# A change to a kernel

A Trainium2 kernel in raw Bass. Each change is traced through the code before it is run; then its result is given, and at the end why.

## The inputs

From the reference program:

~~~python
D_MODEL = 1024
BATCH = 1
SEQ = 512
DEPTH = 2
GRID_W = 64
CTX_LEN = 256
EPS = 1e-6
A_HEADS = 4
A_QK_DIM = 64
A_V_DIM = 2 * A_QK_DIM
B_HEADS = 8
B_HEAD_DIM = 64
A_Q_W = A_HEADS * 2 * A_QK_DIM
A_V_W = A_HEADS * A_V_DIM
B_W = B_HEADS * B_HEAD_DIM
ATTN_SPLITS = [A_Q_W, 2 * A_Q_W, 2 * A_Q_W + A_V_W, 2 * A_Q_W + A_V_W + B_W, 2 * A_Q_W + A_V_W + 2 * B_W]
ATTN_IN_W = 2 * A_Q_W + A_V_W + 3 * B_W
ATTN_OUT_W = A_V_W + B_W
Q_BLOCK = 128
NA_ROWS = 8
NA_COLS = 16
ROPE_BASE = 10000.0
CHUNK = 128
C_GROUPS = 8
C_WIDTH = D_MODEL
C_GROUP_W = C_WIDTH // C_GROUPS
PEER_HEADS = 8
N_KEYS = 128
N_EXPERTS = N_KEYS * N_KEYS
PEER_KEY_DIM = 256
PEER_HALF = PEER_KEY_DIM // 2
PEER_TOPK = 16
PEER_BLOCK = 128
N_ATTN_LAYERS = (DEPTH + 1) // 2
N_CHUNK_LAYERS = DEPTH // 2
kernel_name = "hybrid_diffattn_natten_chunkgmlp_peer_prefix"
_drawn_inputs = setup_inputs
def setup_inputs(seed: int = 0) -> dict:
    key = jax.random.key(seed)
    ks = jax.random.split(key, 26)
    D = D_MODEL
    La, Lc = N_ATTN_LAYERS, N_CHUNK_LAYERS
    def nrm(k, shape, s):
        return jax.random.normal(k, shape, jnp.float32) * s
    return {
        "x": nrm(ks[0], (BATCH, SEQ, D), 1.0),
        "c": nrm(ks[1], (BATCH, D), 1.0),
        "ctx": nrm(ks[2], (BATCH, CTX_LEN, D), 1.0),
        "c_ctx": nrm(ks[3], (D,), 1.0),
        "w_mod": nrm(ks[4], (DEPTH, D, 6 * D), D ** -0.5),
        "b_mod": nrm(ks[5], (DEPTH, 6 * D), 0.02),
        "attn_w_in": nrm(ks[6], (La, D, ATTN_IN_W), D ** -0.5),
        "attn_w_out": nrm(ks[7], (La, ATTN_OUT_W, D), ATTN_OUT_W ** -0.5),
        "lambda_q1": nrm(ks[8], (La, A_QK_DIM), 0.1),
        "lambda_k1": nrm(ks[9], (La, A_QK_DIM), 0.1),
        "lambda_q2": nrm(ks[10], (La, A_QK_DIM), 0.1),
        "lambda_k2": nrm(ks[11], (La, A_QK_DIM), 0.1),
        "subln_g": 1.0 + nrm(ks[12], (La, A_V_DIM), 0.05),
        "na_rpb": nrm(ks[13], (La, B_HEADS, 2 * NA_ROWS - 1, 2 * NA_COLS - 1), 0.5),
        "chunk_w_in": nrm(ks[14], (Lc, D, 2 * C_WIDTH), D ** -0.5),
        "chunk_b_in": nrm(ks[15], (Lc, 2 * C_WIDTH), 0.02),
        "chunk_ln_g": 1.0 + nrm(ks[16], (Lc, C_WIDTH), 0.05),
        "chunk_ln_b": nrm(ks[17], (Lc, C_WIDTH), 0.02),
        "chunk_w_s": nrm(ks[18], (Lc, C_GROUPS, CHUNK, CHUNK), CHUNK ** -0.5),
        "chunk_b_s": 1.0 + nrm(ks[19], (Lc, C_GROUPS, CHUNK), 0.05),
        "chunk_w_out": nrm(ks[20], (Lc, C_WIDTH, D), C_WIDTH ** -0.5),
        "peer_w_query": nrm(ks[21], (DEPTH, D, PEER_HEADS * PEER_KEY_DIM), D ** -0.5),
        "peer_sub_keys": nrm(ks[22], (DEPTH, PEER_HEADS, 2, N_KEYS, PEER_HALF), PEER_HALF ** -0.5),
        "peer_u": nrm(ks[23], (DEPTH, N_EXPERTS, D), D ** -0.5),
        "peer_v": nrm(ks[24], (DEPTH, N_EXPERTS, D), PEER_HEADS ** -0.5),
        "final_norm_g": 1.0 + nrm(ks[25], (D,), 0.05),
    }
def setup_inputs(seed=0):
    import zlib
    import numpy as np
    out = dict(_drawn_inputs(seed))
    spreads = {}
    factors = {'lambda_k1': 5.891, 'lambda_q2': 6.397, 'chunk_b_in': 3.39, 'chunk_ln_b': 4.607}
    for name, (base, spread) in spreads.items():
        noise = np.random.default_rng([zlib.crc32(name.encode()), seed]).standard_normal(out[name].shape)
        drawn = base * np.exp(spread * noise) if base else spread * noise
        out[name] = jnp.asarray(drawn.astype(out[name].dtype))
    for name, factor in factors.items():
        out[name] = (out[name] * factor).astype(out[name].dtype)
    return out
~~~

## The kernel

This version passes the check below. Parts that the changes do not touch are left out, as marked.

~~~python
import math
from contextlib import ExitStack
import numpy as np
import concourse.bass as bass
from concourse import mybir
F32 = mybir.dt.float32
F32R = mybir.dt.float32r
BF16 = mybir.dt.bfloat16
F16 = mybir.dt.float16
U32 = mybir.dt.uint32
ACT = mybir.ActivationFunctionType
ALU = mybir.AluOpType
AX = mybir.AxisListType.X
P = 128
D = 1024
KT = D // P
T = 512
TT = T // P
TC = 256
TK = T + TC
KK = TK // P
CW = 512
# ... lines 23 to 25 left out
HA, HB, DH = 4, 8, 64
QK_SCALE = DH ** -0.5
LAM_INIT = 0.8 - 0.6 * math.exp(-0.3 * 0)
EPS = 1e-6
PH, NKEY, TOPK = 8, 128, 16
HP = 2 * PH
NE = NKEY * NKEY
DEPTH = 2
NEG = -3.0e38
# ... lines 35 to 37 left out
NT = NE // P
NG = NKEY // 2
TD = T - P
ROUTE = (1, 2, 3, 0)
REST_AT = 13
# ... lines 43 to 54 stand in the diff
NVROW = 4
NVRAW = 5
FULL, SHORT = 4, 4
NCAND = FULL * TOPK + (TOPK - FULL) * SHORT
BASE = 17408
def at_least(eng, sem, value):
    if isinstance(value, int) and value <= 0:
        return
    eng.wait_ge(sem, value)
class Chain:
    def __init__(self, eng, sem, start=0):
        self.eng, self.sem, self.n = eng, sem, start
# ... lines 67 to 70 left out
def backbone(nc, a, out):
    with ExitStack() as ctx:
        def sb(name, kib, shape, dt=F32):
            return nc.alloc_sbuf_tensor_at(name, shape, dt, offset=BASE + int(kib * 1024))
        def sem(name):
            return ctx.enter_context(nc.semaphore(name))
# ... lines 77 to 79 left out
        ident = sb("ident", 17.25, [P, P])
        iota = sb("iota", 17.75, [P, P])
# ... lines 82 to 89 left out
        iota8 = sb("iota8", 22.75, [P, NKEY // TOPK])
        carrier = sb("carrier", 22.6875, [P, 1])
        iota16 = sb("iota16", 22.125, [P, TOPK])
# ... lines 93 to 161 left out
        qhi_first = [[sb(f"qhi{layer}_{n}", at, [P, KT, P], F32R) for n, at in enumerate(places)]
                     for layer, places in enumerate(((112, 116, 96), (112, 116, 104)))]
        qhi_ring = [sb(f"qhi{n}", at, [P, KT, P], F32R) for n, at in enumerate((96, 100, 104, 28, 32, 36))]
        rdiag = sb("rdiag", 108, [P, TT, P])
        vrow = [sb(f"vrow{n}", at, [P, D]) for n, at in enumerate((60, 64, 68, 182))]
        acc = sb("acc", 74, [P, D])
        eidx = sb("eidx", 187.5, [P, NPK], U32)
        aidx = sb("aidx", 188, [P, NPK], U32)
# ... lines 170 to 176 stand in the diff
        ohi = sb("ohi", 56, [P, KT, T], F32R)
        olo = sb("olo", 24, [P, KT, T], F32R)
# ... lines 179 to 181 left out
        ylo = sb("ylo", 88, [P, KT, T], F32R)
        mixhi = [[sb(f"mixhi{part}_{n}", at, [P, CW], F32R) for n, at in enumerate(places)]
# ... lines 184 to 189 stand in the diff
        topi = sb("topi", 181, [P, PH, 2, TOPK], U32)
        candv = sb("candv", 182, [P, PH, TOPK])
        candi = sb("candi", 182.5, [P, PH, TOPK], U32)
        shifted = sb("shifted", 183, [P, 2, PH, TOPK], U32)
        rank = sb("rank", 184, [P, 2, PH, TOPK])
        zsum = sb("zsum", 185, [P, 2, PH])
        key1 = sb("key1", 185.5, [P, PH, TOPK])
        pick = [sb(f"pick{r}", 187.5 + 2 * r, [P, 4, PH, TOPK]) for r in range(TT)]
        Vraw = [sb(f"Vraw{n}", at, [P, D]) for n, at in enumerate((108, 112, 84, 196, 200))]
        Vhi = [sb(f"Vhi{n}", at, [P, D], F32R) for n, at in enumerate((116, 120, 88))]
        Vlo = [sb(f"Vlo{n}", at, [P, D], F32R) for n, at in enumerate((124, 128, 92))]
        act = [sb(f"act{n}", at, [P, TD]) for n, at in enumerate((132, 80, 82, 72))]
        Gin = [sb(f"Gin{n}", at, [P, TD]) for n, at in enumerate((186, 204, 96, 97.5))]
# ... lines 203 to 209 stand in the diff
        ps = ctx.enter_context(nc.psum_tensor("ps", [P, 8, T], F32))
        def scores_of(u):
            b = 3 * (u % 2)
            return ps[:, b:b + 3, :].rearrange("p b n -> p (b n)").rearrange("p (m k) -> p m k", m=2)
        turned = ps[:, 6, :]
        o_bank = ps[:, 7, 0:P]
        osums = ps[:, 7, P:P + HA * TT]
# ... lines 217 to 228 left out
        slot_of, landed_by, before = [], [], []
        taken = [[] for _ in range(RING + 1)]
        for n, (kind, layer, c) in enumerate(chunks):
# ... lines 232 to 239 left out
        IN_BANKS = 6
# ... lines 241 to 250 left out
        def columns(c, f, x, xl):
            lo = ring_lo[slot_of[W_IN + c]]
            cols = slice(f * P, (f + 1) * P)
# ... lines 254 to 257 left out
        def tokens(c, x, xl, tt):
            lo = ring_lo[slot_of[W_IN + c]]
            cols = slice(tt * P, (tt + 1) * P)
# ... lines 261 to 264 left out
        for c, (name, dst) in enumerate((("rope", qaT), ("rope", kaT), ("v", va), ("copy", qbT), ("copy", kbT),
                                         ("v", vb))):
            if name == "v":
                for tt in range(KK):
                    x, xl, at = (xinhi, xinlo, tt) if tt < TT else (xchi, xclo, tt - TT)
# ... lines 270 to 356 left out
        pick_ready = sem("pick_ready")
        bias_used = sem("bias_used")
        bank_shared = sem("bank_shared")
        H_step = sem("H_step")
# ... lines 361 to 366 stand in the diff
        vrow_in = [sem(f"vrow_in{n}") for n in range(NVROW)]
        acc_done = sem("acc_done")
# ... lines 369 to 385 left out
        G_in = [sem(f"G_in{n}") for n in range(4)]
# ... lines 387 to 461 left out
        def query_bank(n):
            return ps[:, (2, 3, 1, 0)[n] if n < 4 else 2 + n % 2, :]
        R_BANK = 6
        def pair_of(m):
# ... lines 466 to 471 stand in the diff
            return 0 if m < SUM_AT else min(NPK, ((m - SUM_AT + 1) * NPK + NT - SUM_AT - 4) // (NT - SUM_AT - 3))
        n_mixer = [KT, 2 * KT]
        n_peer = [KT, 2 * KT]
        def chunk_used(n):
            kind, layer, c = chunks[n]
            if kind == "attn_in":
# ... lines 478 to 487 left out
        def _(sp):
# ... lines 489 to 491 left out
            sp.dma_start(ident[:, :], a["ident"]).then_inc(consts_in, 16)
            def load_chunk(n):
                if before[n] is not None:
                    sp.wait_ge(*chunk_used(before[n]))
                kind, layer, c = chunks[n]
# ... lines 497 to 522 left out
            for dst, name in ((cosT, "cosT"), (sinT, "sinT"), (rot, "rot"), (lamin, "lam"), (sublg, "subln_g"),
                              (iota, "iota"), (iota16, "iota16"), (iota8, "iota8"),
                              (fing, "final_g"), (bu, "bu"), (mask, "mask"), (ones_row, "ones_row")):
                sp.dma_start(dst[tuple(slice(None) for _ in dst.shape)], a[name]).then_inc(tab_in, 16)
            events = [(KT * (c - 1), 1, c) for c in range(2, NIN)]
            events += [(PART_AT[mbefore[m]], 0, m) for m in range(SOON, PARTS * NCH)]
            for _, what, n in sorted(events):
                (load_chunk if what else load_mod_part)(n)
# ... lines 531 to 539 stand in the diff
                else:
                    sp.wait_ge(bias_used, h - 1)
                sp.dma_start(btab[h % 2][:, :, :, :], a["btab"][2 * h:2 * h + 2].rearrange("h p s k -> p h s k")
                             ).then_inc(bias_in[h % 2], 16)
                if h == 1:
                    sp.wait_ge(zeros_ready, 1)
                    for n in range(NZERO):
# ... lines 547 to 553 left out
            def load_V(layer, m):
# ... lines 555 to 562 left out
                else:
                    sp.wait_ge(pick_ready, (layer + 1) * TT)
                sp.dma_start(Vraw[m % NVRAW][:, :], a["V"][layer, m // 2, m % 2]).then_inc(V_in[m % NVRAW], 16)
            def load_act(layer, m):
                if m >= 4:
                    sp.wait_ge(H_ready, layer * NT + m - 3)
                elif m == 0:
                    sp.wait_ge(pick_ready, (layer + 1) * TT)
# ... lines 571 to 573 left out
                sp.dma_start(act[m % 4][:, :], act_dram[layer][m, :, P:T]).then_inc(act_in[m % 4], 16)
            def load_gates(layer, m):
                if m >= 4:
# ... lines 577 to 583 stand in the diff
                        sp.wait_ge(up_mm, layer * NT + 2 * (pair - 2))
                    sp.dma_start(Uraw[pair % 3][:, :, :], a["UT"][layer, pair]).then_inc(U_in[pair % 3], 16)
                for pair in range(3):
                    load_U(pair)
                for m in range(NT):
                    if m % 2 == 0 and 2 <= m < NT - 4:
# ... lines 590 to 601 stand in the diff
                    load_act(layer, m)
                load_gates(layer, 2)
# ... lines 604 to 633 left out
        def _(act_e):
# ... lines 635 to 676 left out
            def row_to_sbuf(n):
                act_e.wait_ge(row_mm, n + 1)
                nc.scalar.copy(modrow[:, n, :], ps[0:2, n, :]).then_inc(row_out, 1)
# ... lines 680 to 716 left out
            def probsT_out(u, n):
# ... lines 718 to 721 left out
                nc.scalar.copy(ATbuf[u % 2][:, b0 * P:b1 * P], turned[:, 0:(b1 - b0) * P]).then_inc(probsT_ready, 1)
# ... lines 723 to 764 left out
            def split_query(layer, n):
                w = W_Q[layer] + n // 4
                slot, cols = query_tile(layer, n)
# ... lines 768 to 773 left out
                nc.scalar.copy(qhi_of(layer, n)[:, :, :], ring[slot][:, :, cols]).then_inc(U_hi, 1)
# ... lines 775 to 777 left out
            def peer_route(layer):
# ... lines 779 to 783 left out
                def split_U(m):
                    slot, cols = pair_of(m)
# ... lines 786 to 791 left out
                    nc.scalar.copy(Uhi[(HP + m) % 3][:, :, :], Uraw[slot][:, :, cols]).then_inc(U_hi, 1)
# ... lines 793 to 805 left out
                def gelu(m):
                    i = layer * NT + m
# ... lines 808 to 813 stand in the diff
                for m in range(NT):
                    if 1 <= m < NT - 2:
# ... lines 816 to 818 left out
                        store_act(m - 1)
                    if m in EXP_AT:
# ... lines 821 to 826 stand in the diff
                        split_V(layer, 1)
                store_act(NT - 1)
# ... lines 829 to 876 left out
        def _(pe):
            def chunk_landed(n):
                pe.wait_ge(w_in[slot_of[n]], landed_by[n])
            def modulation(i):
# ... lines 881 to 883 left out
                for j in range(4):
                    col = (4 * i + j) * 2
                    mm = nc.tensor.matmul(ps[:, 7, col:col + 1], macc[:, i % 2, j * P:(j + 1) * P],
                                          ones[:, 0:1], start=True, stop=True)
                mm.then_inc(mod_mm, 1)
            def modulation_rows(n):
# ... lines 890 to 896 left out
                mm.then_inc(row_mm, 1)
            def modulation_columns(n):
# ... lines 899 to 903 left out
                mm.then_inc(mod_mm, 1)
# ... lines 905 to 1037 left out
            def mix_products(g, ready, count, tile, sem, bias=None, after=None):
                for k in range(KT):
                    pe.wait_ge(mix_split, g * KT + k + 1)
                    pe.wait_ge(ready, count + k + 1)
                    for j in range(4):
# ... lines 1043 to 1046 left out
                        if k == KT - 1:
                            if bias is not None:
                                mm = bias(g, bank)
                            mm.then_inc(sem, 1)
                    if k < KT - 1:
                        mm.then_inc(mix_used, 1)
                    if after is not None:
                        after(k)
            def weights_still(hi, lo):
                def tile(g, k, j):
                    cols = slice(j * P, j * P + P)
# ... lines 1058 to 1067 left out
            def v_bias(g, bank):
                cols = slice((g - 2) * CW, (g - 1) * CW)
# ... lines 1070 to 1072 left out
            def peer_route(layer):
                def key_scores(n):
# ... lines 1075 to 1077 left out
                    for r in range(TT):
                        mm = nc.tensor.matmul(ps[:, 4 + n % 2, r * P:(r + 1) * P], qT[n % 2][:, r * P:(r + 1) * P],
                                              keysT[:, n, :], start=True, stop=True)
                    mm.then_inc(score_done, 1)
                def query(n, k):
                    slot, cols = query_tile(layer, n)
                    hi, lo = qhi_of(layer, n)[:, k, :], ring_lo[slot][:, k, cols]
                    for j, (w, x) in enumerate(((hi, xhi), (hi, xlo), (lo, xhi))):
                        mm = nc.tensor.matmul(query_bank(n), w, x[:, k, :],
# ... lines 1087 to 1089 left out
                for k in range(KT):
                    pe.wait_ge(x_split, 2 * layer * KT + k + 1)
                    for n in range(NQ1):
                        mm = query(n, k)
                        if k == KT - 1:
                            mm.then_inc(q_mm, 1)
                pe.wait_ge(keys_in, 16 * (layer + 1))
                for n in range(NQ1, HP):
# ... lines 1098 to 1101 left out
                    for k in range(KT):
                        mm = query(n, k)
                    mm.then_inc(q_mm, 1)
# ... lines 1105 to 1107 left out
                def up(m):
# ... lines 1109 to 1113 left out
                    at_least(pe, act_done, i - 1)
                    slot, cols = pair_of(m)
                    for k in range(KT):
                        hi, lo = Uhi[(HP + m) % 3][:, k, :], Ulo[slot][:, k, cols]
                        for j, (w, x) in enumerate(((hi, xhi), (hi, xlo), (lo, xhi))):
# ... lines 1119 to 1127 stand in the diff
                    pe.wait_ge(H_ready, i + 1)
                    for d in range(KT):
                        if m == 0 and d == 6:
                            pe.wait_ge(act_done, (layer + 1) * NT)
                        cols = slice(d * P, (d + 1) * P)
                        for j, (w, x) in enumerate(((Vhi, Hhi), (Vhi, Hlo), (Vlo, Hhi))):
                            mm = nc.tensor.matmul(down_bank(d)[:, P:T], w[m % 3][:, cols], x[m % 3][:, :],
                                                  start=(m == 0 and j == 0), stop=(m == NT - 1 and j == 2))
                        if m == NT - 1:
                            if d == 0:
                                pe.wait_ge(acc_done, (layer + 1) * NPK)
                            mm = nc.tensor.transpose(down_bank(d)[:, 0:P], acc[:, cols], ident[:, :])
                            mm.then_inc(dn_last, 1)
                    if m < NT - 1:
                        mm.then_inc(dn_mm, 1)
# ... lines 1143 to 1164 left out
            for g in range(KT):
                at_least(pe, y_ready, g - 1)
                for tt in range(TT):
                    mm = nc.tensor.matmul(ps[:, 4 + g % 2, tt * P:(tt + 1) * P], vsb[:, tt, g * P:(g + 1) * P],
                                          wsT[:, g, :], start=True, stop=True)
                mm.then_inc(sv_mm, 1)
# ... lines 1171 to 1178 left out
        def _(pool):
            def mix_rest(i0, i1):
                for i in range(i0, i1):
                    pool.wait_ge(mix_hi, i + 1)
                    n = mix_slot(i)
                    nc.gpsimd.tensor_tensor(ring_lo[n][:, mix_row(i), :], ring[n][:, mix_row(i), :],
                                            mixhi_of(i)[:, :].bitcast(F32), ALU.subtract).then_inc(mix_split, 1)
# ... lines 1186 to 1189 left out
            def peer_rests(layer):
                pair(2 * layer + 2, 0)
                for n in range(HP):
# ... lines 1193 to 1196 left out
                    slot, cols = query_tile(layer, n)
# ... lines 1198 to 1200 left out
                for m in range(REST_AT):
                    pool.wait_ge(U_hi, layer * NW + HP + m + 1)
                    slot, cols = pair_of(m)
                    nc.gpsimd.tensor_tensor(Ulo[slot][:, :, cols], Uraw[slot][:, :, cols],
                                            Uhi[(HP + m) % 3][:, :, :].bitcast(F32),
                                            ALU.subtract).then_inc(U_split, 1)
            def put_gates(layer):
# ... lines 1208 to 1213 stand in the diff
                    for k in range(TOPK):
                        nc.gpsimd.indirect_dma_start(
                            G_dram[layer].rearrange("m p (t o) -> (m p t) o", o=1),
                            bass.IndirectOffsetOnAxis(ap=gidx[r][:, h * TOPK + k:h * TOPK + k + 1], axis=0),
                            pick[r][:, 3, h, k:k + 1], None, compute_op=ALU.add).then_inc(G_put[r], 16)
            def peer_rows(layer):
                def gather_act(p):
                    nc.gpsimd.indirect_dma_start(
                        picked[:, :, :].rearrange("p h k -> p (h k)")[:, p:p + 1], None,
                        act_dram[layer].rearrange("m p (t o) -> (m p t) o", o=1),
                        bass.IndirectOffsetOnAxis(ap=aidx[:, p:p + 1], axis=0)).then_inc(picked_in[p // TOPK], 16)
# ... lines 1225 to 1247 left out
            for k in range(KT):
                pool.wait_ge(y_hi, k + 1)
                nc.gpsimd.tensor_tensor(ylo[:, k, :], yT[:, k, :], yhi[:, k, :].bitcast(F32),
                                        ALU.subtract).then_inc(y_split, 1)
# ... lines 1252 to 1256 left out
        def _(dve):
# ... lines 1258 to 1275 left out
            def stats(n):
                width, inv = NORMS[n][1], RINV[n]
                if n >= 2:
                    dve.wait_ge(sq_summed, (n - 1) * len(SUMMED))
                    nc.vector.tensor_scalar(roots[:, 0, :], ps[:, NORM_BANK[n], 0:TT], EPS, 1.0 / (D * D),
                                            ALU.add, ALU.mult).then_inc(ms_ready, 1)
# ... lines 1282 to 1306 left out
            def scaled(n):
# ... lines 1308 to 1315 left out
                for k in range(KT):
                    scale = fing[:, k:k + 1] if sc is None else mods[:, layer, sc + k, who:who + 1]
                    nc.vector.scalar_tensor_tensor(out=dst[:, k, :], in0=src[:, k, :], scalar=scale,
                                                   in1=inv, op0=ALU.mult, op1=ALU.mult).then_inc(x_scaled, 1)
# ... lines 1320 to 1323 left out
            def sum_part(m):
# ... lines 1325 to 1331 left out
                for k in range(rows):
# ... lines 1333 to 1335 left out
                    else:
                        ins = nc.vector.scalar_tensor_tensor(out=macc[:, i % 2, :], in0=w, scalar=c,
                                                             in1=macc[:, i % 2, :], op0=ALU.mult, op1=ALU.add)
# ... lines 1339 to 1341 left out
            def rest_of_in(i):
                n = W_IN + i // KT
                dve.wait_ge(in_hi, i + 1)
# ... lines 1345 to 1351 stand in the diff
            modulation(0, sc1, g1, 2)
            scaled(0)
# ... lines 1354 to 1360 left out
            for k in range(KT):
                rest_of_x(0, k)
# ... lines 1363 to 1368 stand in the diff
                if i + 4 < NIN * KT:
                    rest_of_in(i + 4)
# ... lines 1371 to 1376 left out
                if i - 1 in ROPE_AT:
# ... lines 1378 to 1381 left out
                    nc.vector.tensor_tensor(ropes[rope], ropes[rope], ropetmp[:, :], ALU.add).then_inc(rope_out, 1)
# ... lines 1383 to 1396 left out
            def maxima(u):
                kind, h, qt = units[u]
# ... lines 1399 to 1402 left out
                else:
                    step(nc.vector.tensor_reduce(mxc[:, u % 2, :], scores_of(u)[:, :, T:TK], AX, ALU.max))
                    row = NA_ROWS - 1 - 2 * qt
                    for m in range(2):
                        near = scores_of(u)[:, m, 0:T]
                        last = nc.vector.tensor_tensor_reduce(
                            out=near, in0=near,
                            in1=btab[h % 2][:, m, row:row + NA_ROWS, :].rearrange("p r c -> p (r c)"),
                            scale=1.0, scalar=mxc[:, u % 2, m:m + 1], op0=ALU.add, op1=ALU.max,
# ... lines 1412 to 1415 left out
                nc.vector.tensor_scalar(nmx[:, j:j + 2], mx[:, j:j + 2], -QK_SCALE, None,
                                        ALU.mult).then_inc(nmax_ready, 1)
            def probabilities(u):
                kind, h, qt = units[u]
# ... lines 1420 to 1437 left out
                last.then_inc(probs_ready, 1)
            def mean_squares():
# ... lines 1440 to 1443 left out
                nc.vector.scalar_tensor_tensor(out=oms[:, 0, :], in0=osums, scalar=float(D // P), in1=oms[:, 1, :],
                                               op0=ALU.mult, op1=ALU.add).then_inc(oms_ready, 1)
# ... lines 1446 to 1483 left out
            def add_projection(layer):
                for f in range(KT):
                    dve.wait_ge(h_mm, layer * KT + f + 1)
                    nc.vector.scalar_tensor_tensor(out=hT[:, f, :], in0=ps[:, f, :],
                                                   scalar=mods[:, layer, g1 + f, 0:1], in1=hT[:, f, :],
                                                   op0=ALU.mult, op1=ALU.add).then_inc(h_added, 1)
# ... lines 1490 to 1492 left out
            def peer_route(layer):
                def rest_of_U(m):
                    slot, cols = pair_of(m)
                    dve.wait_ge(U_hi, layer * NW + HP + m + 1)
                    nc.vector.tensor_tensor(Ulo[slot][:, :, cols], Uraw[slot][:, :, cols],
                                            Uhi[(HP + m) % 3][:, :, :].bitcast(F32), ALU.subtract).then_inc(U_rest, 1)
                def picks(order):
# ... lines 1500 to 1505 left out
                    def top16(rows, vals, ids, src, points):
# ... lines 1507 to 1511 left out
                        for i in rows:
                            last = nc.vector.max_index(ids(i)[:, 0:8], vals(i)[:, 0:8], src(i))
# ... lines 1514 to 1516 left out
                        for i in rows:
                            last = nc.vector.match_replace(src(i), vals(i)[:, 0:8], src(i), NEG)
# ... lines 1519 to 1521 left out
                        for i in rows:
                            last = nc.vector.max(vals(i)[:, 8:16], src(i))
# ... lines 1524 to 1526 left out
                        for i in rows:
                            last = nc.vector.max_index(ids(i)[:, 8:16], vals(i)[:, 8:16], src(i))
# ... lines 1529 to 1534 left out
                    for a0, a1, nb in ((0, FULL, TOPK), (FULL, TOPK, SHORT)):
                        shape = [P, PH, a1 - a0, nb]
                        c0 = 0 if a0 == 0 else FULL * TOPK
                        last = nc.vector.tensor_tensor(
# ... lines 1539 to 1559 left out
                    shape = [P, PH, TOPK, TOPK]
                    for half, keys in enumerate((key1[:, :, :], chosen[:, 2, :, :])):
                        step(nc.vector.tensor_tensor(eq[:, :, :, :],
                                                     iota16[:, :].unsqueeze(1).unsqueeze(1).to_broadcast(shape),
                                                     rank[:, half, :, :].unsqueeze(3).to_broadcast(shape),
                                                     ALU.is_equal))
                        step(nc.vector.tensor_tensor(eq[:, :, :, :], eq[:, :, :, :],
                                                     topi[:, :, half, :].unsqueeze(2).to_broadcast(shape), ALU.mult))
                        between(10 + 2 * half)
                        step(nc.vector.tensor_reduce(keys, eq[:, :, :, :], AX, ALU.add))
                        between(11 + 2 * half)
# ... lines 1571 to 1581 stand in the diff
                    nc.vector.tensor_scalar(aidx[:, :].rearrange("p (h k) -> p h k", h=PH), key1[:, :, :],
                                            float(T), row_no[:, 0:1], ALU.mult, ALU.add).then_inc(idx_ready, 1)
                def weights(order):
                    chosen = pick[ROUTE[order]]
                    dve.wait_ge(gate_exp, layer * TT + order + 1)
                    step(nc.vector.tensor_reduce(zsum[:, 0, :], chosen[:, 3, :, :], AX, ALU.add))
                    step(nc.vector.reciprocal(zsum[:, 1, :], zsum[:, 0, :]))
# ... lines 1589 to 1600 stand in the diff
                    picks(order)
# ... lines 1602 to 1608 stand in the diff
                    nc.vector.tensor_tensor(Vlo[m % 3][:, :], Vraw[m % NVRAW][:, :], Vhi[m % 3][:, :].bitcast(F32),
                                            ALU.subtract).then_inc(V_split, 1)
                def gated(m):
                    dve.wait_ge(act_in[m % 4], 16 * (layer * NT // 4 + m // 4 + 1))
                    dve.wait_ge(G_in[m % 4], 16 * (layer * NT // 4 + m // 4 + 1))
                    nc.vector.tensor_tensor(Hf[m % 2][:, :], act[m % 4][:, :], Gin[m % 4][:, :], ALU.mult
                                            ).then_inc(H_step, 1)
                def rounded(m):
                    i = layer * NT + m
                    dve.wait_ge(H_step, i + 1)
# ... lines 1619 to 1621 left out
                def rest_of_H(m):
                    i = layer * NT + m
                    dve.wait_ge(H_hi, i + 1)
                    nc.vector.tensor_tensor(Hlo[m % 3][:, :], Hf[m % 2][:, :], Hhi[m % 3][:, :].bitcast(F32),
                                            ALU.subtract).then_inc(H_ready, 1)
                def add_row(p):
                    h, k = p // TOPK, p % TOPK
                    if k == 0:
                        dve.wait_ge(picked_in[h], 16 * TOPK * (layer + 1))
# ... lines 1631 to 1653 left out
                for d in range(KT):
                    dve.wait_ge(dn_last, layer * KT + d + 1)
                    nc.vector.scalar_tensor_tensor(out=hT[:, d, :], in0=down_bank(d),
                                                   scalar=mods[:, layer, g2 + d, 0:1], in1=hT[:, d, :],
                                                   op0=ALU.mult, op1=ALU.add).then_inc(dn_added, 1)
# ... lines 1659 to 1669 left out
            for tt in range(TT):
                for c in range(2):
                    last = nc.vector.bn_stats(bnst[:, tt, c, :], vsb[:, tt, c * CW:(c + 1) * CW])
                step(last)
                last = nc.vector.bn_aggr(bnag[:, tt, :], bnst[:, tt, :, :])
            step(last)
            nc.vector.tensor_scalar(rstd[:, 0, :], bnag[:, :, 1], EPS, None, ALU.add).then_inc(var_ready, 1)
            dve.wait_ge(std_ready, 1)
            step(nc.vector.reciprocal(rstd[:, 1, :], rstd[:, 0, :]))
            for tt in range(TT):
# ... lines 1680 to 1682 left out
                nc.vector.tensor_tensor(row, row, lnb[:, :], ALU.add).then_inc(v_normed, 1)
            dve.wait_ge(u_gelu, KT)
            for g in range(KT):
# ... lines 1686 to 1690 left out
                nc.vector.tensor_tensor(yT[:, g, :], svb[:, g % 2, :], uT[:, g, :], ALU.mult).then_inc(y_ready, 1)
# ... lines 1692 to 1701 left out
    axis, half, i = d // 32, d % 32 // 16, d % 16
# ... lines 1703 to 1714 left out
        "iota": np.tile(np.arange(P, dtype=f), (P, 1)), "iota16": np.tile(np.arange(TOPK, dtype=f), (P, 1)),
        "iota8": np.tile(np.arange(0, NKEY, TOPK, dtype=f), (P, 1)),
# ... lines 1717 to 1761 left out
~~~

## The check

Each version is built for the chip and then run in the instruction-level simulator with its race detector on. The run must end, and the outputs must be finite and agree with the reference within bounds. A version can fail by a data race, a semaphore race, a deadlock, NaN or inf, wrong values, a read of memory that it has not written, or a refusal by the build. The simulator fills memory that was never written with NaN and refuses most reads of bytes that still belong to an earlier tile. The race detector takes semaphore waits and drains, with what follows from them, as order. Queue order serves between TensorE's matmuls and transposes, except in the row-tile case below; on another engine it does not order a compute instruction's write after an earlier compute instruction's read, whatever the distance. It also counts as data races, when nothing orders them, two engines on one PSUM bank and 32-partition quadrant, reads included; two matmuls from different row tiles of one tiling mode into one bank and quadrant; and two Pool instructions in which different Q7 cores both read or both write the same 16 partitions, the cores being counted from each operand's start partition. A wait on an engine's compute instruction covers its earlier compute instructions. Most reads of SBUF or PSUM bytes last written under another tensor's name are refused, padding included.

## Change 1, to the kernel above

~~~diff
--- before.py
+++ after.py
@@ -43,12 +43,23 @@
 POINTS = 14
 EXP_AT = {11: 0, 26: 1, 40: 2, 54: 3}
 WEIGHTS_AT = 56
-PUTS = ((0, 0), (0, 1), (0, 2), (1, 0), (0, 3), (1, 1), (0, 4), (2, 0), (1, 2), (0, 5), (2, 1), (1, 3),
-        (0, 6), (2, 2), (1, 4), (0, 7), (2, 3), (1, 5), (2, 4), (1, 6), (2, 5), (1, 7), (2, 6), (2, 7))
-NZ = 3 * P // 2
-ZROWS = 16
-ZERO_AT = 40
-NZERO = NE * TD // (P * ZROWS * NZ)
+PUTS = ((0, 0), (0, 1), (0, 2), (0, 3), (1, 0), (0, 4), (1, 1), (0, 5), (1, 2), (0, 6), (1, 3), (0, 7),
+        (1, 4), (1, 5), (1, 6), (1, 7))
+PUT_TILES = (1, 2)
+HOT_TILE = 3
+PD = P * len(PUT_TILES)
+ZROWS = 8
+ZERO_AT = 36
+NZERO = NT // ZROWS
+TOK = 8
+NB = P // TOK
+CHT = 32
+NCHT = P // CHT
+NPIECE = 4
+TURN_AT = 58
+HOTS_AT = 64
+NHI = NKEY // TOPK
+GSCALE = float(2 ** 15)
 LEAD = 112
 NPK = PH * TOPK
 SUM_AT = 8
@@ -170,7 +181,7 @@
         picked = sb("picked", 188.5, [P, PH, TOPK])
         row_no = sb("row_no", 22.625, [P, TT])
         gidx = [sb(f"gidx{r}", 187.5 + 2 * r, [P, NPK], U32) for r in range(TT)]
-        zeros = sb("zeros", 206, [P, NZ])
+        zeros = sb("zeros", 23, [P, PD])
         act_st = [sb("act_st0", 196, [P, T]), sb("act_st1", 20, [P, T])]
         qT = [sb(f"qT{n}", 24 + 2 * n, [P, T]) for n in range(2)]
         ring_lo = [sb(f"ring_lo{n}", 134 + 16 * n, [P, KT, CW], F32R) for n in range(RING + 1)]
@@ -184,6 +195,18 @@
                  for part, places in enumerate(((72, 74, 104, 106), (120, 122, 124, 126)))]
         keysT = sb("keysT", 198, [P, HP, NKEY])
         S = sb("S", 108, [P, HP, TT, NKEY])
+        hot_hi = sb("hot_hi", 140, [P, 2, P // 2, NHI], F16)
+        hot_lo = sb("hot_lo", 143, [P, P // 2, TOPK], F16)
+        hot_at = sb("hot_at", 145, [P, P // 2, NHI], F16)
+        Ahot = [sb(f"Ahot{n}", at, [P, 2, TOK, P], F16) for n, at in enumerate((148, 156, 180))]
+        Bhot = [sb(f"Bhot{n}", at, [P, TOK, P], F16) for n, at in enumerate((154, 162, 184))]
+        wpart = sb("wpart", 136, [P, 2, P], F16)
+        wleft = sb("wleft", 137, [P, P])
+        pick2 = sb("pick2", 137.5, [P, P], F16)
+        iotah = sb("iotah", 139, [P, P], F16)
+        G_st = [sb("G_st0", 24, [P, NKEY, CHT]), sb("G_st1", 164, [P, NKEY, CHT])]
+        key1u = sb("key1u", 186, [P, 3, PH, TOPK], U32)
+        pickT = sb("pickT", 204, [P, 4, P])
         eq = sb("eq", 140, [P, PH, TOPK, TOPK])
         cand = sb("cand", 140, [P, 2, PH, NCAND])
         topv = sb("topv", 180, [P, PH, 2, TOPK])
@@ -203,7 +226,9 @@
         Hf = [sb(f"Hf{n}", 24 + 2 * n, [P, TD]) for n in range(2)]
         Hhi = [sb(f"Hhi{n}", 28 + 2 * n, [P, TD], F32R) for n in range(3)]
         Hlo = [sb(f"Hlo{n}", 34 + 2 * n, [P, TD], F32R) for n in range(3)]
-        G_dram = [nc.dram_tensor(f"G_scratch{layer}", (NT, P, TD), F32, kind="Internal").ap()
+        G_dram = [nc.dram_tensor(f"G_scratch{layer}", (NT, P, PD), F32, kind="Internal").ap()
+                  for layer in range(DEPTH)]
+        GH_dram = [nc.dram_tensor(f"GH_scratch{layer}", (NT, P, P), F32, kind="Internal").ap()
                   for layer in range(DEPTH)]
         act_dram = [nc.dram_tensor(f"act_scratch{layer}", (NT, P, T), F32, kind="Internal").ap()
                     for layer in range(DEPTH)]
@@ -361,6 +386,12 @@
         zeros_ready = sem("zeros_ready")
         G_zeroed = sem("G_zeroed")
         G_put = [sem(f"G_put{r}") for r in range(TT)]
+        pickT_out = sem("pickT_out")
+        pickT_mm = sem("pickT_mm")
+        hot_ready = sem("hot_ready")
+        G_mm = sem("G_mm")
+        G_out = sem("G_out")
+        G_stored = [sem(f"G_stored{n}") for n in range(2)]
         act_done = sem("act_done")
         idx_ready = sem("idx_ready")
         picked_in = [sem(f"picked_in{h}") for h in range(PH)]
@@ -466,6 +497,11 @@
             return m // 2 % 3, slice(m % 2 * P, m % 2 * P + P)
         def up_bank(m):
             return ps[:, m % 2, :]
+        def hot_bank(half):
+            return ps[:, 2 + half % 4, :]
+        def batches_after(m):
+            b = m - HOTS_AT
+            return [b // 2] if 0 <= b < 2 * NB and b % 2 == 0 else []
         def down_bank(d):
             return ps[:, (d + 2) % KT, :]
         def sums_until(m):
@@ -531,9 +567,8 @@
             for n in range(W_OUT, W_OUT + NOUT):
                 load_chunk(n)
             def zero_gates(layer, n):
-                flat = G_dram[layer].rearrange("m p t -> (m p t)").rearrange("(p n z) -> p n z", p=P, z=NZ)
-                sp.dma_start(flat[:, n * ZROWS:(n + 1) * ZROWS, :],
-                             zeros[:, :].unsqueeze(1).to_broadcast([P, ZROWS, NZ])).then_inc(G_zeroed, 16)
+                sp.dma_start(G_dram[layer][n * ZROWS:(n + 1) * ZROWS].rearrange("m p t -> p m t"),
+                             zeros[:, :].unsqueeze(1).to_broadcast([P, ZROWS, PD])).then_inc(G_zeroed, 16)
             for h in range(HB // 2):
                 if h < 2:
                     sp.wait_ge(proj_mm, len(in_jobs))
@@ -577,7 +612,14 @@
                     sp.wait_ge(H_ready, layer * NT + m - 3)
                 elif m >= 2:
                     sp.wait_ge(up_mm, (layer + 1) * NT)
-                sp.dma_start(Gin[m % 4][:, :], G_dram[layer][m]).then_inc(G_in[m % 4], 16)
+                sp.dma_start(Gin[m % 4][:, 0:PD], G_dram[layer][m]).then_inc(G_in[m % 4], 16)
+                sp.dma_start(Gin[m % 4][:, PD:TD], GH_dram[layer][m]).then_inc(G_in[m % 4], 16)
+            def store_gates(layer, c, piece):
+                if piece == 0:
+                    sp.wait_ge(G_out, (layer * NCHT + c + 1) * (CHT // 4))
+                keys = slice(piece * NKEY // NPIECE, (piece + 1) * NKEY // NPIECE)
+                sp.dma_start(GH_dram[layer][keys, :, c * CHT:(c + 1) * CHT].rearrange("m p t -> p m t"),
+                             G_st[c % 2][:, keys, :]).then_inc(G_stored[c % 2], 16)
             def peer_loads(layer):
                 def load_U(pair):
                     if pair >= 3:
@@ -590,12 +632,17 @@
                         load_U(m // 2 + 2)
                     if layer == 0 and ZERO_AT <= m < ZERO_AT + 2 * NZERO and m % 2 == 1:
                         zero_gates(1, (m - ZERO_AT) // 2)
+                    piece = (m - HOTS_AT) // 2 - NB // NCHT
+                    if m % 2 == 0 and 0 <= piece < NCHT * NPIECE:
+                        store_gates(layer, piece // NPIECE, piece % NPIECE)
                     if m == LEAD:
                         load_V(layer, 0)
                         load_V(layer, 1)
                         load_act(layer, 0)
-                for r in range(1, TT):
+                for r in PUT_TILES:
                     sp.wait_ge(G_put[r], 16 * NPK * (layer + 1))
+                for n in range(2):
+                    sp.wait_ge(G_stored[n], 16 * NPIECE * (layer + 1) * NCHT // 2)
                 load_gates(layer, 0)
                 load_gates(layer, 1)
                 for m in range(1, 4):
@@ -808,6 +855,17 @@
                     act_e.wait_ge(up_mm, i + 1)
                     at_least(act_e, act_stored[m % 2], 16 * (i // 2))
                     nc.scalar.activation(act_st[m % 2][:, :], up_bank(m), ACT.Gelu_apprx_tanh).then_inc(act_done, 1)
+                def gates_out(b):
+                    c = b * TOK // CHT
+                    if b * TOK % CHT == 0:
+                        at_least(act_e, G_stored[c % 2], 16 * NPIECE * (layer * NCHT // 2 + c // 2))
+                    for i in range(2):
+                        half = (layer * NB + b) * 2 + i
+                        act_e.wait_ge(G_mm, half + 1)
+                        t0 = b * TOK % CHT + 4 * i
+                        nc.scalar.activation(G_st[c % 2][:, :, t0:t0 + 4].rearrange("p i t -> p t i"),
+                                             hot_bank(half).rearrange("p (t i) -> p t i", t=4), ACT.Copy,
+                                             scale=1.0 / GSCALE).then_inc(G_out, 1)
                 def store_act(m):
                     act_e.wait_ge(act_done, layer * NT + m + 1)
                     act_e.dma_start(act_dram[layer][m], act_st[m % 2][:, :]).then_inc(act_stored[m % 2], 16)
@@ -821,6 +879,8 @@
                         r = ROUTE[EXP_AT[m]]
                         act_e.wait_ge(gate_logits, layer * TT + EXP_AT[m] + 1)
                         nc.scalar.activation(pick[r][:, 3, :, :], pick[r][:, 3, :, :], ACT.Exp).then_inc(gate_exp, 1)
+                    for b in batches_after(m):
+                        gates_out(b)
                     if m == NT - 3:
                         split_V(layer, 0)
                     if m == NT - 2:
@@ -1119,9 +1179,33 @@
                             mm = nc.tensor.matmul(up_bank(m), w, x[:, k, :],
                                                   start=(k == 0 and j == 0), stop=(k == KT - 1 and j == 2))
                     mm.then_inc(up_mm, 1)
+                def turn_picks():
+                    pe.wait_ge(pick_ready, layer * TT + ROUTE.index(HOT_TILE) + 1)
+                    for n in range(4):
+                        mm = nc.tensor.transpose(ps[:, 7, n * P:(n + 1) * P],
+                                                 pick[HOT_TILE][:, n, :, :].rearrange("p h k -> p (h k)"), ident[:, :])
+                    mm.then_inc(pickT_mm, 1)
+                def gate_weights(b):
+                    n = layer * NB + b
+                    pe.wait_ge(hot_ready, n + 1)
+                    for i in range(2):
+                        half = n * 2 + i
+                        at_least(pe, G_out, half - 3)
+                        for t in range(4 * i, 4 * i + 4):
+                            for w in range(2):
+                                mm = nc.tensor.matmul(hot_bank(half)[:, t % 4 * P:(t % 4 + 1) * P],
+                                                      Bhot[b % 3][:, t, :], Ahot[b % 3][:, w, t, :],
+                                                      start=(w == 0), stop=(w == 1))
+                        mm.then_inc(G_mm, 1)
                 for m in range(NT):
                     up(m)
+                    if m == TURN_AT:
+                        turn_picks()
+                    for b in batches_after(m):
+                        gate_weights(b)
             def peer_dense(layer):
+                pe.wait_ge(G_out, (layer + 1) * P // 4)
+                pe.wait_ge(pickT_out, layer + 1)
                 for m in range(NT):
                     i = layer * NT + m
                     pe.wait_ge(V_split, i + 1)
@@ -1208,6 +1292,7 @@
                 pool.wait_ge(G_zeroed, 16 * NZERO * (layer + 1))
                 for order, h in PUTS:
                     r = ROUTE[order]
+                    assert r in PUT_TILES
                     if h == 0:
                         pool.wait_ge(pick_ready, layer * TT + order + 1)
                     at_least(pool, G_put[r], 16 * (layer * NPK + h * TOPK))
@@ -1345,7 +1430,6 @@
                 nc.vector.tensor_tensor(ring_lo[slot_of[n]][:, i % KT, :], slots[n][:, i % KT, :],
                                         inhi[i % 4][:, :].bitcast(F32), ALU.subtract).then_inc(in_split, 1)
             dve.wait_ge(consts_in, 64)
-            nc.vector.memset(zeros[:, :], 0.0).then_inc(zeros_ready, 1)
             stats(0)
             step(nc.vector.memset(zero_row[:, :], 0.0))
             stats(1)
@@ -1363,6 +1447,7 @@
             dve.wait_ge(tab_in, 16 * 12)
             step(nc.vector.tensor_tensor(lamtmp[:, :, :], lamin[:, 0:4:2, :], lamin[:, 1:4:2, :], ALU.mult))
             step(nc.vector.tensor_reduce(lamv[:, 0:2], lamtmp[:, :, :], AX, ALU.add))
+            nc.vector.memset(zeros[:, :], 0.0).then_inc(zeros_ready, 1)
             nc.vector.tensor_scalar(subg8[:, :], sublg[:, :], (1.0 - LAM_INIT) * D, None, ALU.mult
                                     ).then_inc(lam_sum, 1)
             for i in range(NIN * KT):
@@ -1571,11 +1656,19 @@
                     nc.vector.tensor_tensor(chosen[:, 3, :, :], candv[:, :, :],
                                             candv[:, :, 0:1].to_broadcast([P, PH, TOPK]), ALU.subtract
                                             ).then_inc(gate_logits, 1)
+                    if r == HOT_TILE:
+                        step(nc.vector.tensor_copy(key1u[:, 0, :, :], key1[:, :, :]))
+                        nc.vector.tensor_scalar(key1u[:, 1, :, :], key1u[:, 0, :, :], NKEY - TOPK, None,
+                                                ALU.bitwise_and)
+                        step(nc.vector.tensor_scalar(key1u[:, 2, :, :], key1u[:, 0, :, :], TOPK - 1, None,
+                                                     ALU.bitwise_and))
+                        nc.vector.tensor_copy(chosen[:, 0:2, :, :], key1u[:, 1:3, :, :])
+                        return
                     step(nc.vector.scalar_tensor_tensor(out=key1[:, :, :], in0=key1[:, :, :], scalar=float(NKEY),
                                                         in1=chosen[:, 2, :, :], op0=ALU.mult, op1=ALU.add))
-                    if r > 0:
+                    if r in PUT_TILES:
                         nc.vector.tensor_scalar(gidx[r][:, :].rearrange("p (h k) -> p h k", h=PH), key1[:, :, :],
-                                                float(TD), row_no[:, r - 1:r], ALU.mult, ALU.add)
+                                                float(PD), row_no[:, r - 1:r], ALU.mult, ALU.add)
                         return
                     nc.vector.tensor_scalar(eidx[:, :].rearrange("p (h k) -> p h k", h=PH), key1[:, :, :],
                                             float(layer * NE), None, ALU.add)
@@ -1589,12 +1682,54 @@
                     nc.vector.tensor_tensor(chosen[:, 3, :, :], chosen[:, 3, :, :],
                                             zsum[:, 1, :].unsqueeze(2).to_broadcast([P, PH, TOPK]), ALU.mult
                                             ).then_inc(pick_ready, 1)
+                def turned():
+                    dve.wait_ge(pickT_mm, layer + 1)
+                    nc.vector.tensor_copy(pickT[:, :, :].rearrange("p n t -> p (n t)"), ps[:, 7, :]
+                                          ).then_inc(pickT_out, 1)
+                def hot_weights():
+                    dve.wait_ge(pickT_out, layer + 1)
+                    step(nc.vector.tensor_copy(iotah[:, :], iota[:, :]))
+                    step(nc.vector.tensor_copy(pick2[:, :], pickT[:, 2, :]))
+                    step(nc.vector.tensor_scalar(wleft[:, :], pickT[:, 3, :], GSCALE, None, ALU.mult))
+                    step(nc.vector.tensor_copy(wpart[:, 0, :], wleft[:, :]))
+                    step(nc.vector.tensor_tensor(wpart[:, 1, :], wleft[:, :], wpart[:, 0, :], ALU.subtract))
+                def hot_parts(half):
+                    cols = slice(half * P // 2, (half + 1) * P // 2)
+                    at_least(dve, hot_ready, layer * NB + half * NB // 2)
+                    nc.vector.tensor_tensor(hot_lo[:, :, :],
+                                            iota16[:, :].unsqueeze(1).to_broadcast([P, P // 2, TOPK]),
+                                            pickT[:, 1, cols].unsqueeze(2).to_broadcast([P, P // 2, TOPK]),
+                                            ALU.is_equal)
+                    shape = [P, P // 2, NHI]
+                    step(nc.vector.tensor_tensor(hot_at[:, :, :], iota8[:, :].unsqueeze(1).to_broadcast(shape),
+                                                 pickT[:, 0, cols].unsqueeze(2).to_broadcast(shape),
+                                                 ALU.is_equal))
+                    for w in range(2):
+                        last = nc.vector.tensor_tensor(hot_hi[:, w, :, :], hot_at[:, :, :],
+                                                       wpart[:, w, cols].unsqueeze(2).to_broadcast(shape),
+                                                       ALU.mult)
+                    step(last)
+                def one_hots(b):
+                    n = layer * NB + b
+                    at_least(dve, G_mm, n * 2 - 4)
+                    t0 = b % (NB // 2) * TOK
+                    shape = [P, TOK, P]
+                    nc.vector.tensor_tensor(
+                        Bhot[b % 3][:, :, :], iotah[:, :].unsqueeze(1).to_broadcast(shape),
+                        pick2[:, b * TOK:(b + 1) * TOK].unsqueeze(2).to_broadcast(shape), ALU.is_equal)
+                    shape = [P, TOK, NHI, TOPK]
+                    for w in range(2):
+                        last = nc.vector.tensor_tensor(
+                            Ahot[b % 3][:, w, :, :].rearrange("p t (a b) -> p t a b", b=TOPK),
+                            hot_hi[:, w, t0:t0 + TOK, :].unsqueeze(3).to_broadcast(shape),
+                            hot_lo[:, t0:t0 + TOK, :].unsqueeze(2).to_broadcast(shape), ALU.mult)
+                    last.then_inc(hot_ready, 1)
                 dve.wait_ge(S_ready, (layer + 1) * HP)
                 if layer == 0:
                     step(nc.vector.tensor_tensor_reduce(
                         out=eq[:, 0, 0:PH, :].rearrange("p j k -> p (j k)"), in0=ident[:, :],
                         in1=iota[:, :], scale=1.0, scalar=0.0, op0=ALU.mult, op1=ALU.add, accum_out=row_no[:, 0:1]))
-                for r in range(1, TT - 1):
+                for r in range(1, len(PUT_TILES)):
                     if layer == 0:
                         nc.vector.tensor_scalar(row_no[:, r:r + 1], row_no[:, 0:1], float(r * P), None, ALU.add)
                 for order in range(TT):
@@ -1602,7 +1737,15 @@
                 for m in range(REST_AT + (TT - 1) * POINTS, NT):
                     if m == WEIGHTS_AT:
                         weights(TT - 1)
+                    if m == TURN_AT + 2:
+                        turned()
+                        hot_weights()
+                    if m in (HOTS_AT - 2, HOTS_AT + NB - 2):
+                        hot_parts((m - HOTS_AT + 2) // NB)
                     rest_of_U(m)
+                    b = (m - HOTS_AT + 1) // 2
+                    if m % 2 == 1 and 0 <= b < NB:
+                        one_hots(b)
             def peer_dense(layer):
                 def rest_of_V(m):
                     dve.wait_ge(V_hi, layer * NT + m + 1)
~~~

### Trace

1. The diff in order.
 - Constants: `PUTS` shrinks to orders 0 and 1, `PUT_TILES=(1,2)`, `HOT_TILE=3`, `PD=256`. Zeroing becomes `ZROWS=8`, `NZERO=16`. Hot-path constants are new.
 - SBUF: `zeros` moves to 23 KiB. New tensors are `hot_*`, `Ahot`, `Bhot`, `wpart`, `wleft`, `pick2`, `iotah`, `G_st`, `key1u` and `pickT`.
 - DRAM: `G_dram` narrows to 256 columns and `GH_dram` is new.
 - Semaphores: `pickT_out`, `pickT_mm`, `hot_ready`, `G_mm`, `G_out`, `G_stored[2]`.
 - `hot_bank` covers banks 2 to 5; `batches_after` is new.
 - SP: new zeroing pattern, two DMAs in `load_gates`, `store_gates`, final waits.
 - ACT: `gates_out`.
 - PE: `turn_picks` in bank 7, `gate_weights`, two waits before dense.
 - Pool: an assert.
 - DVE: memset moved, hot branch in `picks`, `turned`, `hot_weights`, `hot_parts`, `one_hots`.

2. Do the new tensors overlap one another or nearby constants? `zeros` is 256*4 = 1 KiB, 23 to 24; `iota8` ends at 22.78. `hot_hi` is 2 KiB (140 to 142), `hot_lo` 2 KiB (143 to 145), `hot_at` 1 KiB (145 to 146). The `Ahot` tensors are 4 KiB each: 148 to 152, 156 to 160, 180 to 184. The `Bhot` tensors are 2 KiB each: 154 to 156, 162 to 164, 184 to 186. `key1u` is 1.5 KiB and ends at 187.5, where `pick0` starts. `G_st` is 128*32*4 = 16 KiB: 24 to 40 and 164 to 180. None overlap each other. `pickT` at 204 to 206 covers the tail of `keysT`, whose matmuls precede the picks. `Uraw` and `Ulo` placements are left out.

3. Zeroing. 16 DMAs times 8 rows is 128 = `NT`. The old count was 16384*384/(128*16*192) = 16, so `16 * NZERO` is unchanged. The memset still increments `zeros_ready`, and SP waits for it before the first use. Token offset `row_no[:, r-1]` for tiles 1 and 2 gives p and p+128, both below 256; `range(1, 2)` writes column 1. This matches the row length `PD`.

4. Hot branch of `picks`. `key1u[1]` has no step of its own, but the following `step` waits on a later DVE instruction, which covers it. The copy into `chosen[:, 0:2]` is covered by the later `pick_ready`. `ROUTE.index(3)` is 2, so PE waits for `pick_ready` >= 3, which is the weights of order 2. All four parts of `pick[3]` are then written.

5. Bank 7. Four 128x128 fp32 transposes fill 2 KiB. DVE waits for `pickT_mm`, copies and increments `pickT_out`; dense waits for `pickT_out` before `down_bank(5)`, which is bank 7. This is ordered.

6. DVE trips. The loop starts at m = 13+42 = 55: weights at 56, `turned` at 60, `hot_parts(0)` at 62, `one_hots(0)` at 63, `one_hots(7)` at 77, `hot_parts(1)` at 78 behind `hot_ready` >= 8, `one_hots(15)` at 93. Slot reuse: n = 3 waits for `G_mm` >= 2, both halves of batch 0. n = 15 waits for 26, which finishes batch 12. In `hot_parts` the step on `hot_at` precedes its two readers, and `step(last)` precedes `one_hots`.

7. PE and ACT trips. Batch b runs after up(64+2b). Each half writes 4*128 columns, one bank; each column group closes (`w` 0, 1) before the next `start`, so the cleared bits described in the Trainium skill's PSUM page harm no open sum. Half 4 reuses bank 2 behind `G_out` >= 1; half 31 waits for 28. Dense waits for 32 per layer. The product is key2 by key1, matching `G_st[p, key1, t]`. The scaled weight is at most 32768, below the fp16 maximum.

8. Can these loops block each other? `one_hots(0)` follows `rest_of_U(63)`; PE reaches up(64) and then waits for it, while DVE needs nothing from PE beyond earlier ups. `gates_out(8)` at m=80 waits for `G_stored[0]` >= 64. SP issues pieces 0 to 3 at m = 72, 74, 76, 78, after `G_out` >= 8, which ACT reaches at m=70. Chunk 3's last piece is at m=102. The end waits are 16*4*1*2 = 128 for each semaphore, the exact total. No cycle is visible.

9. `load_gates`. It now issues two DMAs:
 `Gin[m % 4][:, 0:PD]` with `.then_inc(G_in[m % 4], 16)` and `Gin[m % 4][:, PD:TD]` with `.then_inc(G_in[m % 4], 16)`.
 Each m therefore adds 32. Did its reader change? The last hunk ends at the `Vlo` line, and `gated` stands as printed:
 `dve.wait_ge(G_in[m % 4], 16 * (layer * NT // 4 + m // 4 + 1))`.
 For m=0, layer 0, it waits for 16 while the slot's total is 32. For m=4 it waits for 32, already reached by m=0's loads. For m=124 it waits for 512 of 1024. In layer 1, m=0 waits for 528, passed long before.

10. Does anything else order the second DMA before the read? `act_in` counts another DMA. `H_step`, `H_hi` and `H_ready` come after the multiply. SP's `G_stored` waits precede the issue of these DMAs, not their landing. The multiply reads all of `Gin[m % 4][:, :]`, columns 256 to 383 included. The Trainium skill's DMA page says that two DMAs in flight on one semaphore can together fill a wait before either has landed, and that the same queue gives no completion order. For m=0 the 16 can come from either DMA or a mixture, so the wait is ambiguous. From m=4 the wait does not cover the current load at all, leaving a read of `Gin` against a DMA write.

11. Weighing. The hot path's counts and slots agree. The certain fault is the unchanged `G_in` wait against a doubled increment. It is met first at gated(0) of layer 0: a wait for 16 that two unordered increments of 16 can meet. The unordered read of `Gin` follows immediately, so a data race is the close second, with a stale read behind it. The forecast is a semaphore race at the `G_in` wait.

Verdict before the run: it fails with a semaphore race (chance of passing: 4 in 100).

### Result

The version failed with a semaphore race.

~~~text
SemaphoreRace: DVE (I-31161) waits for semaphore $230 G_in0 >= 16, which can be met by SP (I-675) (incremented it to 16) and also by SP (I-676) (incremented it to 32): on hardware the wait may pass after either.
~~~

## Trying a fix

Steps 9 and 10 found this fault. `DVE (I-31161)` is the `G_in0 >= 16` wait of `gated(0)`; `SP (I-675)` and `SP (I-676)` are the two loads that `load_gates` now issues. The wait needs 32 per use of a slot.

~~~diff
--- before.py
+++ after.py
@@ -1754,5 +1754,5 @@
                 def gated(m):
                     dve.wait_ge(act_in[m % 4], 16 * (layer * NT // 4 + m // 4 + 1))
-                    dve.wait_ge(G_in[m % 4], 16 * (layer * NT // 4 + m // 4 + 1))
+                    dve.wait_ge(G_in[m % 4], 32 * (layer * NT // 4 + m // 4 + 1))
                     nc.vector.tensor_tensor(Hf[m % 2][:, :], act[m % 4][:, :], Gin[m % 4][:, :], ALU.mult
                                             ).then_inc(H_step, 1)
~~~

Each use of a slot adds 32, and the new count is met only when both loads have landed. The next loads into that slot wait for `H_ready`, which follows the multiply, so their increments are ordered after the wait. The last count is 32 * 64 = 2048, exactly the total. The remaining risk is a fault hidden so far: left-out waits around `vrow3`, which shares bytes with `Ahot2`, or layer 1. Chance of passing: 84 in 100.

The patched version passed the check.

The run confirms the patch; the patched version was not run on a chip. It cures the fault and gives up no part of the change; this is the one printed wait on `G_in`.

Where the layer changes, layer 1's loads 0 to 3 have no wait for `H_ready` in `load_gates`; they come behind the waits for `G_put` and `G_stored`, and 2 and 3 also wait for `up_mm`. Their increments are still ordered after layer 0's waits: layer 1's puts wait for `pick_ready`, which DVE increments after layer 0's multiplies. The forecast's `vrow3` risk rested on left-out lines; the check found no fault there.

## Why change 1 failed

The rule that decides the case is stated by the check's message and by the Trainium skill's DMA page: only the full count means that all data has landed, and DMAs that share a semaphore can fill a wait together.

Before the change, one DMA of 16 filled all 384 columns of a `Gin` slot, so 16 per visit was the full count. By the same rule a chip could be harmed too, since the multiply can read gate columns that have not arrived; not run on one.

The trace in hindsight. The forecast was right. Steps 9 and 10 decided it.

Step 8 is false in "DVE needs nothing from PE beyond earlier ups". `turned` waits for `pickT_mm`, which PE increments after up(58), and in layer 1 `one_hots(0)` waits for `G_mm` >= 28. Both are issued earlier, so no cycle follows.

Step 9 is false in "The last hunk ends at the `Vlo` line"; it ends at `dve.wait_ge(V_hi, layer * NT + m + 1)`. `gated` is untouched either way.

Step 2 left `Uraw` and `Ulo` open because their lines are left out. The patched version keeps the hot path and the new placements and passed the check.

To carry over. When one load is split into two DMAs on the same semaphore, recompute every wait on that semaphore for the new total per visit, including waits that lie outside the diff, or give each DMA its own semaphore and wait for both.
